# A change to a kernel

A Trainium2 kernel in raw Bass. Each change is traced through the code before it is run; then its result is given, and at the end why.

## The inputs

From the reference program:

~~~python
D_MODEL = 1024
BATCH = 1
SEQ = 512
DEPTH = 1
DEC_BATCH = 8
DEC_SEQ = 4
PAST_LEN = 4096
PAGE_SIZE = 128
RET_HEADS = 4
RET_QK_DIM = D_MODEL // 8
RET_V_DIM = D_MODEL // 4
RET_CHUNK = 128
RET_THETA = 10000.0
RET_QK = RET_HEADS * RET_QK_DIM
RET_V = RET_HEADS * RET_V_DIM
ATT_GROUPS = ((128, 1), (512, 4), (2048, 16))
N_GROUPS = 3
ATT_HEADS = 4
ATT_HEAD_DIM = 64
ROPE_DIM = ATT_HEAD_DIM // 4
ROPE_THETA = 500000.0
BAND_BLOCK = 128
ATT_W = N_GROUPS * ATT_HEADS * ATT_HEAD_DIM
ATT_OUT = ATT_HEADS * ATT_HEAD_DIM
D_FF = 2816
CONV_W = 3
EPS = 1e-6
IN_WIDTHS = (RET_QK, RET_QK, RET_V, RET_V, ATT_W, ATT_W, ATT_W, D_MODEL, D_MODEL)
D_IN = 2 * RET_QK + 2 * RET_V + 3 * ATT_W + 2 * D_MODEL
kernel_name = 'hybrid_retention_dilated_attn_convffn_step'
F32 = jnp.float32
_drawn_inputs = setup_inputs
def setup_inputs(seed: int = 0) -> dict:
    key = jax.random.key(seed)
    ks = jax.random.split(key, 24)
    nrm = jax.random.normal
    L = DEPTH
    def gain(k):
        return 1.0 + 0.02 * nrm(k, (L, D_MODEL), F32)
    def win_len(w):
        return min(w, PAST_LEN)
    return {
        'x_prompt': nrm(ks[0], (BATCH, SEQ, D_MODEL), F32),
        'x_sample': nrm(ks[1], (DEC_BATCH, DEC_SEQ, D_MODEL), F32),
        'cache_kv_g0': nrm(ks[2], (L, DEC_BATCH, win_len(ATT_GROUPS[0][0]), 2, ATT_HEADS, ATT_HEAD_DIM), F32),
        'cache_kv_g1': nrm(ks[3], (L, DEC_BATCH, win_len(ATT_GROUPS[1][0]), 2, ATT_HEADS, ATT_HEAD_DIM), F32),
        'cache_kv_g2': nrm(ks[4], (L, DEC_BATCH, win_len(ATT_GROUPS[2][0]), 2, ATT_HEADS, ATT_HEAD_DIM), F32),
        'state_ret': 0.5 * nrm(ks[5], (L, DEC_BATCH, RET_HEADS, RET_QK_DIM, RET_V_DIM), F32),
        'state_conv': nrm(ks[6], (L, DEC_BATCH, CONV_W - 1, 2 * D_FF), F32),
        'norm_mix_pre': gain(ks[7]),
        'w_in': nrm(ks[8], (L, D_MODEL, D_IN), F32) * D_MODEL ** -0.5,
        'w_branch_ret': nrm(ks[9], (L, RET_V, D_MODEL), F32) * RET_V ** -0.5,
        'w_branch_attn': nrm(ks[10], (L, ATT_OUT, D_MODEL), F32) * ATT_OUT ** -0.5,
        'w_out': nrm(ks[11], (L, D_MODEL, D_MODEL), F32) * D_MODEL ** -0.5,
        'norm_mix_post': gain(ks[12]),
        'norm_ffn_pre': gain(ks[13]),
        'w_ffn_up': nrm(ks[14], (L, D_MODEL, 2 * D_FF), F32) * D_MODEL ** -0.5,
        'conv_w': nrm(ks[15], (L, CONV_W, 2 * D_FF), F32) * CONV_W ** -0.5,
        'conv_b': 0.02 * nrm(ks[16], (L, 2 * D_FF), F32),
        'w_ffn_down': nrm(ks[17], (L, D_FF, D_MODEL), F32) * D_FF ** -0.5,
        'norm_ffn_post': gain(ks[18]),
    }
def setup_inputs(seed=0):
    import zlib
    import numpy as np
    out = dict(_drawn_inputs(seed))
    spreads = {}
    factors = {'norm_mix_post': 3.51, 'norm_ffn_pre': 2.754, 'conv_b': 3.427, 'norm_ffn_post': 5.004}
    for name, (base, spread) in spreads.items():
        noise = np.random.default_rng([zlib.crc32(name.encode()), seed]).standard_normal(out[name].shape)
        drawn = base * np.exp(spread * noise) if base else spread * noise
        out[name] = __import__('jax').numpy.asarray(drawn.astype(out[name].dtype))
    for name, factor in factors.items():
        out[name] = (out[name] * factor).astype(out[name].dtype)
    return out
~~~

## The kernel

This version passes the check below. Parts that the changes do not touch are left out, as marked.

~~~python
import itertools
import math
from contextlib import ExitStack
import numpy as np
import concourse.bass as bass
from concourse import mybir
D = 1024
KT = D // 128
SEQ = 512
NB = 8
DT = 4
TS = NB * DT
NTOK = SEQ + TS
HALF = NTOK // 2
TILES = 5
PAST = 4096
RH, DK, DV, CHUNK = 4, 128, 256, 128
GROUPS = ((128, 1), (512, 4), (2048, 16))
NG, AH, HD = 3, 4, 64
DFF = 2816
FT = DFF // 128
EPS = 1e-6
SLOT = 1024
NEG = -1e30
S_RET, S_ATT, S_RG, S_GB, S_GA = 0, 16, 34, 42, 58
BA_SLOTS = (S_GA + 7, S_GA + 9)
GA_SLOTS = (*range(S_GA, S_GA + 7), S_GA + 8)
S_OUT = S_GA + 10
S_UP = S_OUT + 8
S_DN = S_UP + 2 * FT
NSLOT = S_DN + FT
BA_W = 256
BLOCKS = ([(S_RET + 4 * n, 4, 2, 512) for n in range(4)] + [(S_ATT + 4 * n, 4, 2, 512) for n in range(4)]
          + [(S_ATT + 16, 2, 4, 256)]
          + [(S_OUT + 4 * n, 4, 2, 512) for n in range(2)] + [(S_DN + 11 * n, 11, 2, 512) for n in range(2)])
BLK_RQ, BLK_RK, BLK_RV, BLK_AQ, BLK_AQK, BLK_AK, BLK_AV, BLK_AV2, BLK_OUT, BLK_DN = 0, 1, 2, 4, 5, 6, 7, 8, 9, 11
ROPE_BLOCKS = (BLK_RQ, BLK_RK, BLK_AQ, BLK_AQK, BLK_AK)
NORM_ORDER = (4, 0, 1, 2, 3)
LAST_ORDER = (4, 0, 1, 2, 3)
ROOTS = {key: n + 1 for n, key in enumerate((("m", 0), ("m", 1), ("h", 0), ("h", 1), ("m", 2), ("h", 2), ("m", 3), ("h", 3), ("m", 4), ("h", 4)))}
HEAD_COLS = {0: slice(0, 128), 1: slice(128, 256), 4: slice(256, 288), 2: slice(288, 416), 3: slice(416, 544)}
UP_HALVES = ((0, 288), (288, 256))
def rows(i):
    return 128 if i < 4 else TS
def cols(i):
    return slice(128 * i, 128 * i + rows(i))
def band_blocks(qb):
    return range(max(qb - 1, 0), qb + 1)
def score_width(qb):
    return 64 * (qb + 1) + 128 * len(band_blocks(qb))
MASK_AT = tuple(sum(score_width(q) for q in range(qb)) for qb in range(5))
# ... lines 52 to 59 stand in the diff
    for i in range(TILES):
        for half in range(2):
            order.append((("x", i, half), 5 + (2 * i + half) % 3))
    turned = lambda b: [(("t", b, i), 5 + i % 3) for i in range(TILES)]
    order += turned(BLK_RQ) + turned(BLK_RK)
    for c in range(4):
        order.append((("S", c), 5))
        if c == 0:
            order.append((("Ss",), 6))
        else:
            order += [(("Us", c - 1, p), (7, 6)[p % 2]) for p in (2, 3)]
            order += turned(BLK_AQ + c - 1)
        order += [(("O", c, 0), 7), (("O", c, 1), 5), (("U", c, 0), 6), (("U", c, 1), 6)]
        order += [(("Os", c), 7)] + [(("Us", c, p), (5, 6)[p]) for p in range(2)]
    order += [(("Us", RH - 1, p), (7, 6)[p % 2]) for p in (2, 3)]
    order += [(("r", g, i), 4 + (i + 1) % 4) for g in range(2) for i in range(TILES)]
    order += [(("s", 0, e), 4 + e) for e in range(2)]
    for n in range(1, 9):
        order += [(("pt", n - 1, e), 6 + e) for e in range(2)]
        if n < 8:
            order += [(("s", n, e), 4 + e) for e in range(2)]
            order.append((("o", n - 1), 4))
    order += [(("st",), 4), (("sn",), 5), (("o", 7), 4), (("sp",), 6), (("spn",), 4), (("sv",), 7), (("so",), 5)]
    order += [(("ba", n, half), 5 + (2 * n + half) % 3) for n in range(KT) for half in range(2)]
    order.append((("os",), 5))
    for p, i in enumerate(NORM_ORDER):
        for half in range(2):
            order.append((("h2", i, half), 5 + (2 * p + half) % 3))
    order += [(("cv", j), 5 + j) for j in range(3)]
    seen, out = {}, {}
    for key, bank in order:
        out[key] = (bank, seen.get(bank, 0))
        seen[bank] = seen.get(bank, 0) + 1
    return out
USES = psum_uses()
SPLIT_KEYS = [k for k in USES if k[0] in ("x", "h2")]
SPLIT_NO = {k: n for n, k in enumerate(SPLIT_KEYS)}
CA_FIELDS = (("ident", 128), ("acos", TILES * 16), ("asin", TILES * 16), ("amask", MASK_AT[4]), ("ms0", 128), ("mnew", NG * 32), ("hsel", 4))
CR_FIELDS = (("rcos", TILES * 64), ("rsin", TILES * 128), ("decT", RH * 128), ("qdec", RH * 128), ("kdec", RH),
             ("decTs", RH * 32), ("qdecs", RH * 32), ("kdecs", RH), ("kown", NB))
def places(fields):
    out, at = {}, 0
    for name, n in fields:
        out[name] = (at, n)
        at += n
    return out, at
CA_AT, CA_N = places(CA_FIELDS)
CR_AT, CR_N = places(CR_FIELDS)
def constant_tables():
    f32 = np.float32
    ca, cr = np.zeros((128, CA_N), f32), np.zeros((128, CR_N), f32)
    def put(a, at, name, v):
        o, n = at[name]
        v = np.asarray(v, np.float64)
        a[:v.shape[0], o:o + n] = v.reshape(v.shape[0], n).astype(f32)
    pos = np.zeros((TILES, 128), f32)
    pos[:4] = np.arange(SEQ).reshape(4, 128)
    pos[4, :TS] = PAST + np.arange(TS) % DT
    af = (np.float64(500000.0) ** (-(np.arange(8, dtype=f32) / f32(8)).astype(np.float64))).astype(f32)
    ang = (pos[:, :, None] * af).astype(f32).astype(np.float64)
    put(ca, CA_AT, "acos", np.concatenate([np.cos(ang), np.cos(ang)], -1).transpose(1, 0, 2))
    put(ca, CA_AT, "asin", np.concatenate([-np.sin(ang), np.sin(ang)], -1).transpose(1, 0, 2))
    rf = (np.float64(10000.0) ** (-(np.arange(64, dtype=f32) * f32(1 / 63)).astype(np.float64))).astype(f32)
    ang = (pos[:, :, None] * rf).astype(f32).astype(np.float64)
    put(cr, CR_AT, "rcos", np.cos(ang).transpose(1, 0, 2))
    put(cr, CR_AT, "rsin", np.concatenate([-np.sin(ang), np.sin(ang)], -1).transpose(1, 0, 2))
    put(ca, CA_AT, "ident", np.eye(128))
    i, j = np.arange(128)[:, None], np.arange(128)[None, :]
    r, q = np.arange(128)[:, None] // 32, np.arange(128)[:, None] % 32
    masks = []
    for qb in range(4):
        key, tile = np.arange(32 * (qb + 1))[None] % 32, np.arange(32 * (qb + 1))[None] // 32
        past = (tile < qb) | (key <= q)
        masks += [np.where(past, 0.0, NEG), np.where(past & ((q - key) % 4 == 0), 0.0, NEG)]
        at_ = 4 * q + r
        masks += [np.where(j >= at_ if kb < qb else j <= at_, 0.0, NEG) for kb in band_blocks(qb)]
    put(ca, CA_AT, "amask", np.concatenate(masks, 1))
    p = np.arange(128)
    b, t, h = p // 16, p // 4 % 4, p % 4
    put(ca, CA_AT, "ms0", np.where(j >= t[:, None], 0.0, NEG))
# ... lines 140 to 163 left out
def build_layer(nc, a, o):
# ... lines 165 to 314 left out
    w_hi, w_lo, w_used, w_seen = sem("w_hi"), sem("w_lo"), sem("w_used"), sem("w_seen")
# ... lines 316 to 457 left out
    def _(pool):
# ... lines 459 to 484 left out
        pool.wait_ge(w_used, 2)
# ... lines 486 to 499 left out
                    store_state(c - 1, q)
                for q in (2, 3):
                    load_state(c, q)
            if c:
                filled(pool, ("Us", c - 1, 3))
            step(nc.gpsimd.tensor_tensor(ks[0:TS], RBk[0:TS, 4, 128 * c:128 * c + 128],
                                         crv("kdecs")[0:TS, c:c + 1].broadcast_to([TS, 128]), ALU.mult))
            nc.gpsimd.tensor_copy(ks3[0:TS], ks[0:TS])
            step(nc.gpsimd.tensor_copy(ks3[TS:2 * TS], ks[0:TS]))
            step(nc.gpsimd.tensor_tensor(ks3[2 * TS:3 * TS], ks[0:TS], ks3[0:TS].bitcast(F), ALU.subtract))
            nc.gpsimd.tensor_tensor(km[0:3 * TS], ks3[0:3 * TS].bitcast(F).unsqueeze(1).broadcast_to([3 * TS, NB, 128]),
                                    crv("kown")[0:3 * TS].unsqueeze(2).broadcast_to([3 * TS, NB, 128]), ALU.mult
                                    ).then_inc(km_ready, 1)
            if c >= 1:
                pool.wait_ge(rope_done, 10 + 5 * c)
                if c == 1:
                    pool.dma_start(qs_dram[:, 0:512], RBq[0:TS, 4, :]).then_inc(qs_out, 16)
                elif c == 2:
                    pool.dma_start(qs_dram[:, 512:768], RBq[0:TS, 4, 0:256]).then_inc(qs_out, 16)
                    store_prompt(0, 0, RBq[:, 0:4, 256:512], k_out)
                    pool.dma_start(new_kv_dram[:, 0, 0:256], RBq[0:TS, 4, 256:512]).then_inc(k_out, 16)
                else:
                    for g in (1, 2):
                        store_prompt(0, g, RBq[:, 0:4, 256 * (g - 1):256 * g], k_out)
                    pool.dma_start(new_kv_dram[:, 0, 256:768], RBq[0:TS, 4, :]).then_inc(k_out, 16)
            for q in (0, 1):
                store_state(c, q)
            if c < 3:
                for q in (0, 1):
                    load_state(c + 1, q)
        for q in (2, 3):
            store_state(RH - 1, q)
        pool.dma_start(o["p_ret"][0, 0].rearrange("h k v -> k h v"), state[:]).then_inc(state_out_done, 16)
        for i in range(TILES):
            pool.wait_ge(b_free[i], BLK_AV2 + 1)
        for g in range(NG):
            store_prompt(1, g, av[:, 0:4, 256 * g:256 * g + 256], av_out)
        pool.dma_start(new_kv_dram[:, 1, :], avs[0:TS, :]).then_inc(av_out, 16)
        for q in range(4):
            pool.wait_ge(s1_out[q], 16 * RH)
        pool.wait_ge(state_out_done, 16)
        def load_piece(n):
            b, g, t = n // 6, n // 2 % NG, 2 * (n % 2)
            if n >= 3:
                pool.wait_ge(s_step, n - 2)
            if g == 0:
                pool.dma_start(kvk[:, n % 3, 0, :], kv_dram[0][0, b, :, 0].rearrange("n h d -> n (h d)")
                               ).then_inc(kk_in[n % 3], 16)
            else:
                src = kv_dram[g][0, b].rearrange("(n r) c h d -> n r c (h d)", r=GROUPS[g][1])[:, t:t + 2, 0]
                pool.dma_start(kvk[:, n % 3], src).then_inc(kk_in[n % 3], 16)
            src = qs_dram[4 * b + t:4 * b + t + 2, 256 * g:256 * g + 256].unsqueeze(0).broadcast_to([128, 2, 256])
            pool.dma_start(qbc[n % 3][:], src).then_inc(q_in[n % 3], 16)
        pool.wait_ge(qs_out, 32)
        pool.wait_ge(k_out, 16 * (NG + 2))
        for n in range(3):
            load_piece(n)
        for g in range(NG):
            last = nc.gpsimd.memset(qbd[g][:], 0.0)
        step(last)
        for g in range(NG):
            for hp in range(2):
                for par in range(2):
                    dst = qbd[g][64 * par:64 * par + 64, hp, :].rearrange("p (n h) -> p n h", h=4)[:, :, 2 * hp + par]
                    last = nc.gpsimd.tensor_copy(dst, aqT[64 * par:64 * par + 64, 2 * g + hp, SEQ:NTOK])
        last.then_inc(qbd_ready, 1)
        for n in range(3, 48):
            load_piece(n)
        def load_values(n):
            b, g = value_piece(n)
            if n >= 12:
                pool.wait_ge(v_used, n - 11)
            src = kv_dram[g][0, b].rearrange("(n r) c h d -> n r c (h d)", r=GROUPS[g][1])[:, 0:DT, 1]
            pool.dma_start(kvv[n % 12 // 3][:, n % 3], src).then_inc(kv_in[n % 12], 16)
        def load_near_values(e):
            for q in range(4):
                b = 2 * q + e
                pool.dma_start(kvw[b][:], kv_dram[0][0, b, :, 1].rearrange("n h d -> n (h d)")).then_inc(kw_in[e], 16)
        pool.wait_ge(qbd_ready, 1)
        pool.wait_ge(w_used, S_GB + 15)
# ... lines 580 to 587 stand in the diff
        for n in range(6, 9):
            load_values(n)
        pool.wait_ge(av_out, 16 * (NG + 1))
        filled(pool, ("o", 7))
        nc.gpsimd.memset(pad0[:], 0.0).then_inc(pads_ready, 1)
        nc.gpsimd.memset(pad1[:], 0.0).then_inc(pads_ready, 1)
        for n in range(9, 12):
            load_values(n)
        load_near_values(1)
        for n in range(12, 16):
            load_values(n)
        def load_residual(i):
            r = rows(i)
            pool.dma_start(xr[0:r, i, :], a["x_prompt"][0, 128 * i:128 * i + 128, :] if i < 4 else
                           a["x_sample"].rearrange("b t d -> (b t) d")).then_inc(x_again[i], 16)
        pool.wait_ge(v_used, 16)
        for i in range(4):
            pool.wait_ge(w_used, S_GA + 6 + i)
            load_residual(i)
        pool.wait_ge(mix_sum, 2)
        load_residual(4)
        pool.wait_ge(mix_sum, 4)
        pool.dma_start(gpost[:], a["norm_mix_post"].broadcast_to([128, D])).then_inc(g2_in, 16)
        pool.wait_ge(mix_sum, 6)
        pool.dma_start(gffn[:], a["norm_ffn_pre"].broadcast_to([128, D])).then_inc(g2_in, 16)
        pool.wait_ge(w_used, S_UP)
        pool.dma_start(cvs[:], a["conv_state"]).then_inc(cvs_in, 16)
        filled(pool, ("h2", NORM_ORDER[-1], 1))
        pool.wait_ge(n_rt, 2 * TILES)
        step(nc.gpsimd.memset(ub[:, :, :, 0:2], 0.0))
        pool.wait_ge(cvs_in, 16)
        pool.sem_inc(tail_done, 4)
        with pool.Fori(0, up_loop) as it:
            for q in range(2):
                for j in range(2):
                    tile = it * 2 + (q + FT * j)
                    u_s = ub[:, q, j, 2 + SEQ:].rearrange("p (b t) -> p b t", t=6)
                    pool.wait_ge(conv_done, it * 4 + (2 * q + j + 1))
                    nc.gpsimd.tensor_copy(u_s[:, :, 0:2], cvs[:, bass.ds(tile * 16, 16)].rearrange("p (b t) -> p b t", t=2)
                                          ).then_inc(head_ready, 1)
                    pool.wait_ge(u_evac[j], it * 2 + (q + 2))
                    nc.gpsimd.tensor_copy(cvt[:, bass.ds(tile * 18, 2)], ub[:, q, j, SEQ:SEQ + 2])
                    nc.gpsimd.tensor_copy(cvt[:, bass.ds(tile * 18 + 2, 16)].rearrange("p (b t) -> p b t", t=2),
                                          u_s[:, :, 4:6]).then_inc(tail_done, 1)
        for j in range(3):
            emptied(pool, ("cv", j))
        for q in range(4):
            c = slice(FT // 2 * 128 * q, FT // 2 * 128 * (q + 1))
            pool.dma_start(o["p_conv"][0, 0, :, c], cvrow[32 * q:32 * q + 2, :]).then_inc(cv_out, 16)
            pool.dma_start(o["s_conv"][0].rearrange("b t n -> (b t) n")[:, c], cvrow[32 * q + 2:32 * q + 18, :]).then_inc(cv_out, 16)
        pool.dma_start(gfin[:], a["norm_ffn_post"].broadcast_to([128, D])).then_inc(gfin_in, 16)
        pool.wait_ge(state_out_done, 16)
        pool.wait_ge(k_out, 16 * (NG + 2))
        pool.wait_ge(av_out, 16 * (NG + 1))
        pool.wait_ge(cv_out, 16 * 8)
    @block.scalar
    def _(act):
        steps = [0]
        def step(ins):
            steps[0] += 1
            ins.then_inc(act_step, 1)
            act.wait_ge(act_step, steps[0])
        def w_split(s):
            act.wait_ge(w_raw[s % 2], 16 * (s // 2 + 1))
            if S_OUT <= s <= S_OUT + 4 or s == S_UP:
                act.wait_ge(w_used, GA_SLOTS[7] + 1)
            elif s == S_OUT + 5:
                act.wait_ge(w_used, BA_SLOTS[1] + 1)
            elif s in (S_OUT + 6, S_OUT + 7):
                act.wait_ge(mix_sum, KT)
            elif s >= 2:
                act.wait_ge(w_used, s - 1)
            nc.scalar.activation(w_halves(s)[0], wraw[:, s % 2, :], ACT.Copy).then_inc(w_hi, 1)
        def split_evac(key, Th, Ts, k0, i):
            b = filled(act, key)
            n = rows(i)
            src = b[:, 0:4 * n].rearrange("p (k n) -> p k n", k=4)
            c = cols(i) if key[0] != "h2" else HEAD_COLS[i]
            ins = nc.scalar.activation(Th[:, k0:k0 + 4, c], src, ACT.Copy)
            if i == 4 and Ts is not None:
                ins = nc.scalar.activation(Ts[:, k0:k0 + 4, :], src, ACT.Copy)
            ins.then_inc(split_hi, 1)
        def tile_end(bi, i):
            if i == 3:
                act.wait_ge(w_used, sum(BLOCKS[bi][:2]))
# ... lines 673 to 834 left out
        for s in range(8):
# ... lines 836 to 840 left out
            act.wait_ge(w_used, S_RG + s + 1)
# ... lines 842 to 872 left out
        for s in range(16):
# ... lines 874 to 880 left out
            w_split(S_GB + s + 2)
            if s % 2 == 0:
                act.wait_ge(w_used, S_GB + s + 1)
# ... lines 884 to 912 left out
        def gate_a(n):
            act.wait_ge(w_used, GA_SLOTS[n] + 1)
# ... lines 915 to 1016 left out
        def columns(at, n, j):
            q, t1 = n % 2, 2 * n + j + 1
            act.wait_ge(w_used, at * 2 + (S_UP + t1))
# ... lines 1020 to 1069 left out
    def _(pe):
# ... lines 1071 to 1081 left out
        def b_block(bi, Th, Tl, Ts, between=None, ready=None, operand=None, opening=None, tail=1, ahead=0):
# ... lines 1083 to 1115 left out
            for s in range(n):
# ... lines 1117 to 1151 left out
                if late:
                    made = [one for both in pair for one in sample_part(both)]
                    made[0].then_inc(w_used, 1)
                    made[-1].then_inc(w_seen, len(pair))
                else:
                    if pair:
                        ones[0].then_inc(w_seen, len(pair) + (ahead if s + 2 >= n else 0))
                    last.then_inc(w_used, tail if s == n - 1 else 1)
# ... lines 1160 to 1162 left out
        def a_tile(slot, Th, Tl, kt, banks, mid=None, w0=0, closes=0):
            for half in range(2):
# ... lines 1165 to 1168 left out
                for k in range(kt):
# ... lines 1170 to 1172 left out
                    if closes and half and k == 0:
                        one.then_inc(w_used, closes)
# ... lines 1175 to 1284 left out
        for s in range(8):
# ... lines 1286 to 1291 left out
            a_tile(S_RG + s, T1h, T1l, KT, 2 * (s % 2), (lambda s=s: turn_outputs(s // 2, 4)) if s in (1, 3) else None
                   ).then_inc(w_used, 1)
# ... lines 1294 to 1348 left out
        for s in range(16):
            slot, n = S_GB + s, s // 2
# ... lines 1351 to 1362 left out
            if s % 2 == 0:
                a_tile(slot, T1h, T1l, KT, 0, middle).then_inc(w_used, 1)
            else:
                a_tile(slot, rTh, rTl, KT, 2, middle).then_inc(w_used, 1)
# ... lines 1367 to 1419 left out
        for n in range(KT - 1):
# ... lines 1421 to 1426 left out
            a_tile(S_GA + n, T1h, T1l, KT, 2 * (n % 2), (lambda n=n: ga_middle(n))).then_inc(w_used, 1)
# ... lines 1428 to 1443 left out
        def branch_slot_done(n):
            emptied(pe, ("ba", n, 1))
            pe.sem_inc(w_used, 1)
# ... lines 1447 to 1477 left out
        def out_step(s):
# ... lines 1479 to 1484 left out
            for i in range(4):
# ... lines 1486 to 1488 left out
                if s == 3:
                    if i < 3:
                        last.then_inc(b_full, 1)
                    else:
                        last.then_inc(w_used, 4)
# ... lines 1494 to 1501 left out
        a_tile(GA_SLOTS[7], T1h, T1l, KT, 2, gate_middle, closes=1).then_inc(w_used, 1)
# ... lines 1503 to 1518 left out
        def out_rows(p, turned):
# ... lines 1520 to 1529 left out
            if i == 3:
                last.then_inc(w_used, 4)
# ... lines 1532 to 1568 left out
        up_half(0, 1).then_inc(w_used, 1)
        up_half(1, 1).then_inc(w_used, 1)
        def up_pair(at, n):
            for j in range(2):
# ... lines 1573 to 1575 left out
                up_half(j, 1).then_inc(w_used, 1)
# ... lines 1577 to 1604 left out
    def _(dve):
# ... lines 1606 to 1788 left out
        for s in range(8):
# ... lines 1790 to 1800 left out
            for _ in range(PIECES_RG[s]):
# ... lines 1802 to 1836 left out
        for s in range(16):
# ... lines 1838 to 1844 left out
            w_split(S_GB + s + 2)
            if s % 2:
                dve.wait_ge(w_used, S_GB + s + 1)
                dve.wait_ge(a_free[0], 4 + n + 1)
                gated(n, gexp[:], 2, mixr[:, n, :], a_free[1])
            for _ in range(PIECES_GB[s] - 1):
# ... lines 1851 to 2089 left out
~~~

## The check

Each version is built for the chip and then run in the instruction-level simulator with its race detector on. The run must end, and the outputs must be finite and agree with the reference within bounds. A version can fail by a data race, a semaphore race, a deadlock, NaN or inf, wrong values, a read of memory that it has not written, or a refusal by the build. The simulator fills memory that was never written with NaN and refuses most reads of bytes that still belong to an earlier tile. The race detector takes semaphore waits and drains, with what follows from them, as order. Queue order serves between TensorE's matmuls and transposes, except in the row-tile case below; on another engine it does not order a compute instruction's write after an earlier compute instruction's read, whatever the distance. It also counts as data races, when nothing orders them, two engines on one PSUM bank and 32-partition quadrant, reads included; two matmuls from different row tiles of one tiling mode into one bank and quadrant; and two Pool instructions in which different Q7 cores both read or both write the same 16 partitions, the cores being counted from each operand's start partition. A wait on an engine's compute instruction covers its earlier compute instructions. Most reads of SBUF or PSUM bytes last written under another tensor's name are refused, padding included.

## Change 1, to the kernel above

~~~diff
--- before.py
+++ after.py
@@ -52,8 +52,8 @@
 def value_piece(n):
     e, g, q = n // 8, 1 + n % 8 // 4, n % 4
     return 2 * q + e, g
-PIECES_RG = 8 * (1,)
-PIECES_GB = 8 * (3, 2)
+PIECES_RG = (2, 2, 1, 1, 1, 1, 1, 1)
+PIECES_GB = 7 * (3, 2) + (2, 1)
 assert sum(PIECES_RG) + sum(PIECES_GB) == 48
 def psum_uses():
     order = []
@@ -580,8 +580,8 @@
         for n in range(3):
             load_values(n)
         pool.wait_ge(s_step, 48)
+        pool.wait_ge(w_used, S_GB + 16)
         load_near_values(0)
-        pool.wait_ge(w_used, S_GB + 16)
         for n in range(3, 6):
             load_values(n)
         pool.wait_ge(a_free[1], 12)
~~~

### Trace

1. The diff in order.
   - `PIECES_RG` goes from eight 1s to `(2, 2, 1, 1, 1, 1, 1, 1)`. It sets how many score pieces (`kvk`, `qbc`, `kk_in`, `q_in`, `s_step`) VectorE runs per slot of the `S_RG` loop.
   - `PIECES_GB` goes from `8 * (3, 2)` to `7 * (3, 2) + (2, 1)`: the same pieces in the `S_GB` loop.
   - On Pool, `pool.wait_ge(w_used, S_GB + 16)` moves above `load_near_values(0)`, which writes `kvw[0], kvw[2], kvw[4], kvw[6]` and raises `kw_in[0]`.

2. Do the counts still cover 48 pieces? RG gives 2+2+6 = 10 and GB gives 7·5+3 = 38, total 48, so the assert holds. The last entry is 1, and `for _ in range(PIECES_GB[s] - 1)` then runs zero times. The remaining piece of each slot must sit in omitted lines 1838 to 1844 or after line 1850; the printed text does not show which.

3. Running total after each slot. RG old: 1, 2, 3, ..., 8. RG new: 2, 4, 5, 6, 7, 8, 9, 10. GB old after s=0: 11, s=1: 13, s=13: 43, s=14: 46, s=15: 48. GB new: 13, 15, 45, 47, 48. The new order is two pieces ahead in the middle and one ahead after s=14.

4. Can the extra pieces at the start starve VectorE? Pieces 0, 1, 2 are loaded before the `qbd` memsets, with no `s_step` wait. Piece 3, now in RG slot 1, needs `pool.wait_ge(s_step, 1)`, which piece 0 supplies. Between them Pool runs `step(last)` and the `tensor_copy` calls out of `aqT`, with no wait on an RG slot. Pool's earlier waits (`b_free[i]`, `s1_out`, `state_out_done`, `qs_out`, `k_out`) already stand before piece 0, which slot 0 needed in the old version too. No cycle appears.

5. Slot reuse of the three-deep buffers. Piece n≥3 writes `kvk[:, n % 3]` after `s_step >= n - 2`, so piece n−3 is finished. For n=3 that is 1, for n=24 it is 22, for n=47 it is 45. The relation depends on the piece number only, so regrouping leaves it intact. Each DMA semaphore `kk_in[n % 3]` again has one load in flight.

6. What did `s_step` imply indirectly? Pool reaches `load_values(0..2)` after `s_step >= 45`. Old: that count came inside s=14. New: it comes at the end of s=13. Is `kvv[0]` still occupied? The explicit `pool.wait_ge(w_used, S_GB + 15)` follows `load_piece(47)` and holds the write until TensorE's slot 14 `a_tile` has finished. A VectorE or ScalarE reader late in slot 14 would be unprotected, but neither the overlay of `kvv` nor such a reader is printed.

7. What of `s_step >= 48`? In the old order s=15 had one piece in the printed loop after `dve.wait_ge(w_used, S_GB + s + 1)`, that is `S_GB + 16`. Count 48 therefore carried the end of TensorE slot 15, which reads `rTh, rTl`. In the new order, if the sole piece is in lines 1838 to 1844, 48 can arrive before that wait. Does `load_near_values(0)` then overwrite something slot 15 reads? The moved wait stands before it, so the `kvw` DMAs still start after slot 15's last matmul. The `.then_inc(w_used, 1)` sits on the matmul itself, and the Trainium skill's PSUM page states that matmuls complete in program order and engine-attached increments fire on completion.

8. VectorE's own slot-15 work, `gated(n, gexp[:], 2, mixr[:, n, :], a_free[1])`, might also be skipped by an early 48. Values 3 to 5 and the near values would then start while `gated` still runs. `load_values(6..8)` is covered by `pool.wait_ge(a_free[1], 12)`. For the earlier ones, a clash needs `kvw` or `kvv[1]` to overlay `gexp`, `mixr` or their inputs; the layout is left out, and no printed line shows such an overlay.

9. Can the moved wait deadlock? It needs slot 15 of TensorE. That slot would have to need `kw_in[0]` for a cycle. In `psum_uses` the sample value product `("sv",)` follows `("o", 7)`, `("sp",)` and `("spn",)`, which rest on all 48 scores. In the old order VectorE reached the end of its pieces only after waiting for slot 15, so TensorE slot 15 could not rest on `kw_in[0]`, whose load needed count 48. If the deferred piece of old slot 15 came after that wait, this is certain; the printed loop shows it did.

10. Do the PSUM uses move? Score pieces draw on no entry of `USES` tied to the piece counts, and the tables' order is unchanged. ScalarE's lines do not name either tuple in the printed part.

11. Weighing: the totals, buffer rotation and waits all close. The riskiest access is the `kvw` load after an earlier `s_step` 48, closed by the moved `pool.wait_ge(w_used, S_GB + 16)`. The remaining risk is a data race between value loads and late VectorE work in slots 14 or 15, through an overlay that is not printed. A pass is forecast.

Verdict before the run: it passes the check (chance of passing: 74 in 100).

### Result

The version passed the check.

## Why change 1 passed

A near version failed with a data race:

~~~text
RaceCondition: Single-core race (core 0)
WRITE(kvw6_115) without proper synchronization with prior op READ(rTl_88) which is PE instruction #2923, but this WRITE is only synchronized with PE instructions through #2900. The current op is SDMA packets on SWDGE queue 0 (qPoolDynamic) engines 0,1,2,3,4,5,6,7,8,9,10,11,12,13,14,15 (#146 on engine 0).
Prior Instruction I-5695 :  PE Matmult out=[dt.float32@bank2_set:[[512, 128], [1, 272]]] in=[dt.float32r@rTl_88_set+3808:[[4352, 128], [1, 272]], dt.float32r@whi_53_set+1920:[[2048, 128], [1, 128]]] start_tensor_calc=False stop_tensor_calc=False tile_size=(128, 128) tile_position=(0, 0) 
[cut]
~~~

From that version to this one:

~~~diff
--- before.py
+++ after.py
@@ -581,6 +581,6 @@
             load_values(n)
         pool.wait_ge(s_step, 48)
+        pool.wait_ge(w_used, S_GB + 16)
         load_near_values(0)
-        pool.wait_ge(w_used, S_GB + 16)
         for n in range(3, 6):
             load_values(n)
~~~

The weak point is the end of the `S_GB` loop. In the kernel before the change, `PIECES_GB[15]` was 2, so `for _ in range(PIECES_GB[s] - 1)` ran one piece after `dve.wait_ge(w_used, S_GB + s + 1)`. `s_step` 48 therefore implied that TensorE had finished slot 15.

Now the last entry is 1 and that loop runs zero times at s=15. The only piece left for the slot must come earlier, likely in the omitted lines before the VectorE wait. `s_step` 48 can then arrive while slot 15 still runs `a_tile(slot, rTh, rTl, KT, 2, middle)`.

The near version had only `pool.wait_ge(s_step, 48)` directly before `load_near_values(0)`. Its message names the pair: the DMA write of `kvw6_115` against matmul #2923, which reads `rTl_88` into bank 2, while the write is ordered with PE only through #2900. `load_near_values(0)` fills `kvw[b]` for b = 0, 2, 4, 6.

Here `pool.wait_ge(w_used, S_GB + 16)` stands before that call, and the increment it waits for is attached to the last matmul of slot 15. The deciding rule comes from the message: the overwrite needs a semaphore path from the earlier reader. That an engine-attached increment fires on completion, with matmuls completing in program order, comes from the Trainium skill's PSUM page.

On a chip. No chip run of this version is shown, and a pass in the simulator leaves that open.

The trace in hindsight. The forecast was right. Step 7 decided it: the old count 48 carried the end of slot 15, the new one need not, and the moved wait restores the order. The totals 10 + 38 = 48, the sums 45, 47 and 48, and the `s_step` values 1, 22 and 45 recount correctly.

Steps 2 and 7 left the place of the remaining piece open; the near version's message supports a place before the VectorE wait. Steps 6 and 8 left overlays of `kvv` and `kvw` open, their layout being left out. The message shows that `kvw[6]` shares bytes with `rTl`, and the pass settles the other overlays for the checker only. Step 10 rested on unprinted lines.

To carry over. When work is redistributed over loop slots, check for each later wait on its counter whether the last count still comes after the other engine's wait that it used to imply. If it does not, another wait from which the reader's completion follows, such as an explicit wait on the reader, must stand before the first write over the reader's bytes.
